# A change to a kernel

A Trainium2 kernel in Tile. Each change is traced through the code before it is run; then its result is given, and at the end why.

## The inputs

From the reference program:

~~~python
D_MODEL = 1024
BATCH = 1
SEQ = 256
DEPTH = 1
DEC_BATCH = 1
DEC_SEQ = 2048
PAST_LEN = 128
GRID_W = 64
WIN_ROWS = 8
WIN_COLS = 16
NA_HEADS = 8
NA_HEAD_DIM = D_MODEL // 16
NA_WIDTH = NA_HEADS * NA_HEAD_DIM
F_GROUPS = 8
F_GROUP_DIM = D_MODEL // 16
F_WIDTH = F_GROUPS * F_GROUP_DIM
MIX_WIDTH = NA_WIDTH + F_WIDTH
IN_WIDTH = 4 * NA_WIDTH + 2 * F_WIDTH
Q_BLOCK_COLS = 16
N_COL_BLOCKS = GRID_W // Q_BLOCK_COLS
K_SLAB_COLS = 2 * Q_BLOCK_COLS
RMS_EPS = 1e-6
NEG_INF = -1e30
kernel_name = 'hybrid_na_fourier_encoder'
_drawn_inputs = setup_inputs
def setup_inputs(seed: int = 0) -> dict:
    key = jax.random.key(seed)
    ks = jax.random.split(key, 12)
    f32 = jnp.float32
    nrm = lambda k, shp: jax.random.normal(k, shp, f32)
    return {
        'x_prompt': nrm(ks[0], (BATCH, SEQ, D_MODEL)),
        'x_sample': nrm(ks[1], (DEC_BATCH, DEC_SEQ, D_MODEL)),
        'w_in': nrm(ks[2], (DEPTH, D_MODEL, IN_WIDTH)) * D_MODEL ** -0.5,
        'rpb': nrm(ks[3], (DEPTH, NA_HEADS, 2 * WIN_ROWS - 1, 2 * WIN_COLS - 1)) * 0.5,
        'w_fourier': nrm(ks[4], (DEPTH, F_WIDTH, F_WIDTH)) * F_WIDTH ** -0.5,
        'b_fourier': nrm(ks[5], (DEPTH, F_WIDTH)) * 0.01,
        'g_pre': 1.0 + 0.1 * nrm(ks[6], (DEPTH, D_MODEL)),
        'g_na': 1.0 + 0.1 * nrm(ks[7], (DEPTH, NA_WIDTH)),
        'g_f': 1.0 + 0.1 * nrm(ks[8], (DEPTH, F_WIDTH)),
        'w_out': nrm(ks[9], (DEPTH, MIX_WIDTH, D_MODEL)) * MIX_WIDTH ** -0.5,
        'g_post': 1.0 + 0.1 * nrm(ks[10], (DEPTH, D_MODEL)),
    }
def setup_inputs(seed=0):
    import zlib
    import numpy as np
    out = dict(_drawn_inputs(seed))
    spreads = {}
    factors = {'b_fourier': 7.811}
    for name, (base, spread) in spreads.items():
        noise = np.random.default_rng([zlib.crc32(name.encode()), seed]).standard_normal(out[name].shape)
        drawn = base * np.exp(spread * noise) if base else spread * noise
        out[name] = __import__('jax').numpy.asarray(drawn.astype(out[name].dtype))
    for name, factor in factors.items():
        out[name] = (out[name] * factor).astype(out[name].dtype)
    return out
~~~

## The kernel

This version passes the check below. Parts that the changes do not touch are left out, as marked.

~~~python
from collections import deque
from contextlib import ExitStack
import numpy as np
import concourse.bacc as bacc
import concourse.bass as bass
import concourse.tile as tile
from concourse import mybir
from concourse.bass_utils import run_bass_kernel_spmd
F32 = mybir.dt.float32
F32R = mybir.dt.float32r
AF = mybir.ActivationFunctionType
ALU = mybir.AluOpType
PSUM = bass.MemoryType.PSUM
DRAM = bass.MemoryType.DRAM
TP, TS = 256, 2048
T = TP + TS
D = 1024
KC = 8
NA = 512
EPS = 1e-6
BIG = 1e30
NCOL = 1168
# ... lines 23 to 32 stand in the diff
WB = 2
SQ = 288
VB = 3
MAN = {mybir.EngineType.Activation, mybir.EngineType.DVE, mybir.EngineType.Pool, mybir.EngineType.SP}
def constants():
    c = {}
    c["ident"] = np.eye(128, dtype=np.float32)
    n1 = np.arange(128)
    f1 = np.zeros((128, 128))
# ... lines 42 to 48 left out
    for g in range(16):
        for kl in range(4):
            k1 = 4 * g + kl
            for k2 in range(16):
# ... lines 53 to 61 left out
                cb = 64 + ca
                r0 = (kl * 2) * 16 + n2
                r1 = (kl * 2 + 1) * 16 + n2
# ... lines 65 to 84 left out
    cs = np.zeros((128, 2, 64))
    c32 = np.zeros((128, 4, 96))
    for b in range(2):
        rows, cols = slice(64 * b, 64 * b + 64), slice(32 * b, 32 * b + 32)
        ang = 2 * np.pi * ((f[:, None] * sl[None, :]) % 64) / 64
        cs[rows, 0, cols] = np.cos(ang)
        cs[rows, 1, cols] = np.where(sl == 0, 0.0, np.sin(ang))
        for x in range(4):
            for r in range(3):
# ... lines 94 to 115 stand in the diff
def layout(inp):
    a = {}
    x = np.concatenate([inp["x_prompt"].reshape(TP, D), inp["x_sample"].reshape(TS, D)], 0)
    a["xn"] = x
    a["xt"] = x[:TP].reshape(4, 2, 32, KC, 128).transpose(1, 4, 3, 0, 2).reshape(2, 128, KC, 128)
    a["xs"] = x[TP:TP + 1024].reshape(4, 4, 2, 32, KC, 128).transpose(0, 2, 5, 4, 1, 3).reshape(8, 128, KC, 128)
    a["xm"] = np.concatenate([x[:TP].reshape(4, 2, 32, D).transpose(1, 0, 2, 3).reshape(2, 128, D),
                              x[TP:].reshape(2, 16, 2, 32, D).transpose(0, 2, 1, 3, 4).reshape(16, 128, D)])
    a["xq"] = x[TP:].reshape(2, 4, 4, 2, 32, 2, 4, 128).transpose(0, 5, 3, 7, 6, 1, 2, 4).reshape(2, 2, 2, 128, 4, 512)
    w = inp["w_in"][0].reshape(KC, 128, 6, 512)
    q, k, v, za, u, zf = [w[:, :, i] for i in range(6)]
    a["wv"] = v.reshape(2, 4, 128, 512).transpose(0, 2, 1, 3)
# ... lines 128 to 142 stand in the diff
    a["gmix"] = np.concatenate([inp["g_na"][0], inp["g_f"][0]]).reshape(8, 128).T
    a["wo"] = inp["w_out"][0].reshape(2, 4, 128, D)
    a["gpost"] = inp["g_post"][0].reshape(1, D)
    return {k: np.ascontiguousarray(v) for k, v in a.items()}
def pbc(ap, n=128):
    return bass.AP(tensor=ap.tensor, offset=ap.offset, ap=[[0, n]] + [list(d) for d in ap.ap[1:]])
def mm3(nc, out, lh, ll, rh, rl, first, last):
    nc.tensor.matmul(out, lh, rh, start=first, stop=False)
    nc.tensor.matmul(out, lh, rl, start=False, stop=False)
    nc.tensor.matmul(out, ll, rh, start=False, stop=last)
def build(tc, A, O):
    nc = tc.nc
    es = ExitStack()
    es.enter_context(tc.manual_schedule(engines={mybir.EngineType.PE}))
    cst = es.enter_context(tc.tile_pool(name="cst", bufs=1))
    dr = es.enter_context(tc.tile_pool(name="dr", bufs=1, space=DRAM))
# ... lines 159 to 165 stand in the diff
    vN, uN = [dr.tile([2, 32, 32, 512], F32, name=n) for n in ("vN", "uN")]
    sD = dr.tile([5, 128, 4, 512], F32, name="sD")
    xD = dr.tile([7, 128, 4, 512], F32, name="xD")
# ... lines 169 to 175 stand in the diff
    epst = cst.tile([128, 1], F32, name="epst")
    nc.vector.memset(epst, EPS)
    gpre = cst.tile([128, KC], F32, name="gpre")
    gmix = cst.tile([128, KC], F32, name="gmix")
    bfs = cst.tile([128, 4], F32, name="bfs")
    invt = cst.tile([128, 18], F32, name="invt")
# ... lines 182 to 188 stand in the diff
    hp = ph.enter_context(tc.tile_pool(name="hp", bufs=1))
    st = ph.enter_context(tc.tile_pool(name="st", bufs=2))
    ps = es.enter_context(tc.tile_pool(name="ps", bufs=3, space=PSUM))
    mmc = [0]
    def mmt(n):
        x = mmc[0] % 5 > 2
        mmc[0] += 1
        return ps.tile([128, n], F32, tag="t" if x else "a", name="mm", bufs=2 if x else 3)
    onesq = hp.tile([128, 128], F32, name="onesq")
    csm = hp.tile([128, 80], F32, name="csm")
    rmask = hp.tile([128, 48], F32, name="rmask")
# ... lines 200 to 202 left out
        return gp.tile(shape, dtype, tag="g", name=name)
# ... lines 204 to 211 left out
    wn = [0]
    def k8(dtype, name, shape=(128, 4, 512)):
        return hp.tile(list(shape), dtype, tag="k8", name=name, bufs=NK)
# ... lines 215 to 219 left out
    def split_w(m, src, ks=range(2)):
# ... lines 221 to 276 left out
    def spread_group(sg):
        ivp[sg] = [ps.tile([128, 512], F32, tag="b", name="iv", bufs=2) for b in range(2)]
        for b in range(2):
            spread(ivp[sg][b], 2 + 8 * sg + 4 * b, 4)
    def p_mm(m, c, kps):
# ... lines 282 to 284 left out
        for kk in range(2 * kps[0], 2 * kps[-1] + 2):
            mm3(nc, acc[m, c], xh_[:, kk], xl_[:, kk], W[m][kk][0], W[m][kk][1], kk == 0, kk == KC - 1)
    def vu_out(m, c):
# ... lines 288 to 290 left out
        nc.scalar.activation(o, acc.pop((m, c)), AF.Copy, scale=invt[:, x:x + 1])
        if s is not None:
            put_rows(m, 0, b, s, o)
# ... lines 294 to 303 stand in the diff
    VC = ((0, 0, 0, 24, 0), (1, 0, 8, 24, 0), (1, 1, 0, 8, 24), (2, 0, 24, 8, 0), (2, 1, 0, 24, 8), (3, 1, 8, 24, 0))
    def v_copy(i):
        x, b, c0, n, d0 = VC[i]
        nc.sync.dma_start(vD[x][:, d0:d0 + n], vN[b][:, c0:c0 + n])
# ... lines 308 to 332 left out
        for kh in range(2):
# ... lines 334 to 336 left out
    def n_scale(x, kh, b, ks=range(4)):
        v_ = nq[kh, b] if x is None else nq[x, kh, b]
        for k in ks if x is None else range(2):
            kk = 4 * kh + 2 * (x or 0) + k
# ... lines 341 to 361 left out
    def n_first(j):
        src = nq[((0, 0), (1, 0), (0, 0), (0, 1), "t3", (1, 0), (1, 1))[j]]
# ... lines 364 to 393 left out
    def op_split(j):
# ... lines 395 to 397 left out
        for x in range(2):
            src = r[x] if j < 2 else f_(r[x])
# ... lines 400 to 408 left out
    def vu(sg, S, hooks):
        seq = [(j, s) for j in range(3) for s in S]
# ... lines 411 to 450 left out
    def w_sums(i, last=False):
# ... lines 452 to 460 left out
    def a_split(i, j):
        x = ASRC[j]
        o = gt([128, 2, 4, 128], F32R, "wa")
        src = wr[i][x[0]][:, 4 * x[1]:4 * x[1] + 4] if type(x) is tuple else wo[i][:, x]
# ... lines 465 to 475 left out
    def b_raw(b):
        wh, wl = [gt(BS, F32R, "w" + x) for x in "hl"]
        src = wp_[b]
        if b < 12:
            nc.scalar.copy(wh, src)
            nc.vector.tensor_tensor(out=wl, in0=src, in1=wh.bitcast(F32), op=ALU.subtract)
        else:
            nc.scalar.activation(wh, src, AF.Copy, scale=-0.125)
            nc.vector.scalar_tensor_tensor(out=wl, in0=src, scalar=-0.125, in1=wh.bitcast(F32), op0=ALU.mult,
                                           op1=ALU.subtract)
# ... lines 486 to 511 stand in the diff
    nc.scalar.preload_act_table_set("natural_log_exp_and_others")
    nc.scalar.copy(warm, ones)
    f1 = st.tile([128, 128], F32, name="f1", bufs=1)
# ... lines 515 to 518 left out
    RV.extend(k8(F32, "rv") for x in range(2))
    RU.extend(k8(F32, "ru") for x in range(2))
# ... lines 521 to 532 left out
    for kp in range(4):
# ... lines 534 to 557 left out
    for kp in range(4):
# ... lines 559 to 576 left out
    for kp in range(4):
# ... lines 578 to 599 left out
    for c in range(3, 6):
# ... lines 601 to 608 left out
        if c == 4:
# ... lines 610 to 614 left out
            for k in range(KC):
                for t in range(2):
                    ts = slice(128 * t, 128 * t + 128)
# ... lines 618 to 633 left out
    for b in range(16):
        kind, blk = divmod(b, 4)
# ... lines 636 to 645 left out
        if b < 8:
            x, y = divmod(b, 2)
            n_scale(None, *divmod(x, 2)[::-1], range(2 * y, 2 * y + 2))
        elif b < 12:
# ... lines 650 to 653 left out
            op_split(b - 14)
        p = mmt(512)[:, :TP]
        wh, wl = wb.pop(b)
# ... lines 657 to 668 stand in the diff
            nc.sync.dma_start((kD if kind == 2 else qD)[blk, :, :TP], o)
    def call(f, *a):
        return lambda: f(*a)
# ... lines 672 to 681 stand in the diff
    for x in range(4, 7):
        at(3 * x - 12, n_first, x)
    for x in range(4):
# ... lines 685 to 703 left out
    for i in range(16):
        sg, pr = divmod(i, 8)
# ... lines 706 to 718 left out
        kind, blk = divmod(2 * pair(i), 4)
# ... lines 720 to 722 left out
            uu[name] = st.tile([128, 512], F32, tag="e", name=name, bufs=6)
            return uu[name]
        def dst(f, b):
# ... lines 726 to 738 stand in the diff
        def store(f):
            ts = slice(TP + 1024 * sg, TP + 1024 * sg + 1024)
            if kind < 2:
                silu_[0] = nc.scalar.activation(o[f], o[f], AF.Silu)
                nc.sync.dma_start(zD[kind, (blk + f) * 128:(blk + f) * 128 + 128, ts], o[f])
            else:
                nc.sync.dma_start((kD if kind == 2 else qD)[blk + f, :, ts], o[f])
        silu_ = [None]
        for j in range(7):
# ... lines 748 to 812 left out
            add = lambda o, u: nc.vector.tensor_tensor(out=e_(o), in0=uu[u], in1=p, op=ALU.add)
# ... lines 814 to 836 left out
    kp = es.enter_context(tc.tile_pool(name="kp", bufs=2, side="right"))
    tp = es.enter_context(tc.tile_pool(name="tp", bufs=1, side="right"))
    tp.tile([128, 8], F32, name="pad")
    jl = es.enter_context(tc.tile_pool(name="jl", bufs=3, side="right"))
# ... lines 841 to 843 left out
    ab = pf.enter_context(tc.tile_pool(name="ab", bufs=1))
    ptb = [ps.tile([128, 512], F32, tag="t", name="ptb", bufs=2) for i in range(2)]
# ... lines 846 to 848 left out
    sm = pg.enter_context(tc.tile_pool(name="smF", bufs=1))
# ... lines 850 to 860 left out
    AB = []
    for m in range(2):
        AB.append([ab.tile([128, 2, NCOL], F32R, name=f"ab{x}{m}") for x in "hl"])
    a32 = ab.tile([96, NCOL], F32R, name="a32")
    AC = [[x[:, c % 2] for x in AB[c // 2]] for c in range(4)]
    def split_ps(dh, dl, src, vec=False):
# ... lines 867 to 871 left out
        for out, cols in sts:
# ... lines 873 to 909 left out
    def pq32():
# ... lines 911 to 913 left out
        nc.scalar.copy(w32, p)
        nc.vector.tensor_tensor(out=w32[32:64], in0=p[32:64], in1=w32[32:64].bitcast(F32), op=ALU.subtract)
    for gq in range(4):
        for c in range(5):
            stage2(gq, zgs[gq], c)
        if gq == 2:
            pq(0)
# ... lines 921 to 1047 stand in the diff
        prep(g)
        prep_v(g)
    load_t(0, 1)
    wo1 = [[gt([128, 2, 512], F32R, "wo1") for c in range(4)] for n in range(2)]
    for n in range(2):
        for c in range(4):
            nc.sync.dma_start(wo1[n][c].bitcast(F32),
# ... lines 1055 to 1071 stand in the diff
        n = 386 if ti == 2 else 384
        cs = slice(384 * ti, 384 * ti + n)
        p1 = ps.tile([128, 512], F32, tag="a", name="py1")
        p2 = ps.tile([128, 512], F32, tag="b", name="py2", bufs=2)
        es_ = slice(e * 128, e * 128 + 128)
        for m, p in ((0, p1), (1, p2)):
            for c in range(2):
                mm3(nc, p[:, :n], PQ[m][0][:, c, es_], PQ[m][1][:, c, es_],
                    AB[m][0][:, c, cs], AB[m][1][:, c, cs], c == 0, m == 1 and c == 1)
# ... lines 1081 to 1083 left out
    def y_out(e, ti, p1, p2, n, f=None):
# ... lines 1085 to 1088 left out
        def comb(out, sl, op, view=None):
# ... lines 1090 to 1093 left out
        nk = 4 if ti == 2 else 6
# ... lines 1095 to 1128 left out
    for e in range(4):
        Y = sqy.tile([128, T], F32, tag="Y", name="Y", bufs=2)
        if e < 3:
# ... lines 1132 to 1141 left out
            for i in range(T // SQ if e < 2 else 1):
                ts = slice(i * SQ, i * SQ + SQ)
                if e == 0:
                    nc.scalar.activation(sqs[:, ts], Y[:, ts], AF.Square)
                elif e == 2:
                    sq = sm.tile([128, SQ], F32, tag="sqf", name="sqf", bufs=2)
                    nc.scalar.activation(sq[:, :TP], Y[:, :TP], AF.Square)
                    nc.gpsimd.tensor_tensor(out=sqs[:, :TP], in0=sqs[:, :TP], in1=sq[:, :TP], op=ALU.add)
                else:
                    sq = sm.tile([128, SQ], F32, tag="sqf", name="sqf", bufs=2)
# ... lines 1152 to 1155 left out
        py = y_mm(e, 2)
        scores(G[0])
        first_soft(G[0], lambda: y_out(e, 2, *py))
        py = y_mm(e, 0)
# ... lines 1160 to 1162 left out
        sq = sm.tile([128, SQ], F32, tag="sqf", name="sqf", bufs=2)
        y_out(e, 0, *py, lambda: (nc.scalar.copy(y0h[0], y0[:, 0]),
                                  nc.scalar.activation(sq[:, :TP], Y[:, :TP], AF.Square)))
        nc.vector.tensor_tensor(out=y0h[1], in0=y0[:, 0], in1=y0h[0].bitcast(F32), op=ALU.subtract)
        soft(G[0], 0)
        soft(G[0], 1)
        nc.sync.dma_start(y0[:, 0], yD[1, :, :, 128:256].rearrange("c p t -> p c t"))
        nc.sync.dma_start(y0[:, 1], zD[0, :, 128:256].rearrange("(c p) t -> p c t", p=128))
        scores(G[1])
# ... lines 1172 to 1178 stand in the diff
    pf.close()
    pt = ExitStack()
    jp = pt.enter_context(tc.tile_pool(name="jp", bufs=2))
    sm = pt.enter_context(tc.tile_pool(name="smA", bufs=2))
    ysq = sm.tile([128, T], F32, name="ysq", bufs=1)
    gpb = sm.tile([128, D], F32, name="gpb", bufs=1)
    V = nc.vector
    def rsq_ops(dst, ssum, n, scale):
# ... lines 1187 to 1189 left out
        V.tensor_scalar(s, ssum, -0.5 * scale, -0.5 * EPS, ALU.mult, ALU.add)
        def second():
            V.tensor_tensor(out=t, in0=y, in1=y, op=ALU.mult)
            V.tensor_tensor(out=t, in0=t, in1=s, op=ALU.mult)
            V.scalar_tensor_tensor(out=dst, in0=t, scalar=1.5, in1=y, op0=ALU.add, op1=ALU.mult)
        later.append(second)
    later = []
    def run_later():
# ... lines 1198 to 1204 stand in the diff
        d["raw"] = sm.tile([128, 4, 128], F32, tag="yr", name="yr", bufs=3)
        nc.sync.dma_start(d["raw"], yD[half, :, :, ts].rearrange("c p t -> p c t"))
        if half:
            d["z"] = sm.tile([128, 4, 128], F32, tag="yz", name="yz", bufs=1)
            nc.sync.dma_start(d["z"], zD[0, :, ts].rearrange("(c p) t -> p c t", p=128))
    def ys_mul(d):
        if d["half"]:
            nc.gpsimd.tensor_tensor(out=d["raw"], in0=d["raw"], in1=d["z"], op=ALU.mult)
# ... lines 1213 to 1222 left out
        V.tensor_tensor(out=d["l"], in0=d["raw"], in1=d["h"].bitcast(F32), op=ALU.subtract)
# ... lines 1224 to 1245 left out
    def f_evac(k):
# ... lines 1247 to 1255 left out
        else:
            V.tensor_scalar(o[:, ns], p, invf[:, t:t + 1], None, ALU.mult)
    def f_norm(ts):
        p = ps.tile([128, 18], F32, tag="c", name="pfn", bufs=1)
        for t in ts:
            nc.tensor.matmul(p[:, t:t + 1], sqs[:, t * 128:t * 128 + 128], ones, start=True, stop=True)
        ts = slice(ts[0], ts[-1] + 1)
        rsq_ops(invf[:, ts], p[:, ts], ts.stop - ts.start, 1.0 / 512)
# ... lines 1264 to 1278 stand in the diff
            else:
                V.tensor_copy(o[:z, h, :n], ptb[h][:z, :n])
        g["pt"] = g.get("pt", []) + [o]
    yt = {}
# ... lines 1283 to 1316 stand in the diff
           5: [(Y, 512, 1110)], 6: [(Y, 1110, 1708)], 7: [(Y, 1708, 2304)]}
    ftiles[0]["h"], ftiles[0]["l"] = y0h
    y_parts(ftiles[1])
    ftiles[1]["raw"], ftiles[1]["z"] = y0[:, 0], y0[:, 1]
    nc.sync.dma_start(yD[1, 3, :, TP:], Y[:, TP:])
    f_mm(0)
    transp(G[0], 0)
# ... lines 1324 to 1332 left out
    pv(G[0])
    ys_load(ftiles[2])
    prep_v(G[2])
    prep(G[4])
    for k in range(2, len(G) + 1):
        pr, i = divmod(k, 9)
# ... lines 1339 to 1353 stand in the diff
            wp = pt.enter_context(tc.tile_pool(name="wp", bufs=1, side="right"))
            WO.extend(wp.tile([128, 4, D], F32R, name="w0%d" % x) for x in range(2))
        if 24 <= k < 32:
# ... lines 1357 to 1371 left out
        if g:
# ... lines 1373 to 1380 left out
            if k in (32, 34):
                a_norm(atiles[:6] if k == 32 else atiles[6:10])
        else:
            a_mm(atiles[0], 0, range(6))
            a_norm(atiles[10:14])
        if f:
# ... lines 1387 to 1394 stand in the diff
        run_later()
        for v, x0, x1 in YSQ.get(k, []):
            nc.scalar.activation(v[:, x0:x1], v[:, x0:x1], AF.Square)
            V.tensor_tensor(out=sqs[:, x0:x1], in0=sqs[:, x0:x1], in1=v[:, x0:x1], op=ALU.add)
        if g:
            f_mm(k, range(6, 12))
        else:
            a_mm(atiles[0], 0, range(6, 12))
        if pr < 3 and i == 8:
# ... lines 1404 to 1411 stand in the diff
            f_evac(k)
        if f:
            pv(f)
        if k == 12:
            pq_.close()
        if k + 1 < len(G):
            prep_v(G[k + 1])
# ... lines 1419 to 1425 stand in the diff
            nc.sync.dma_start(d["xt"], A["xn"][d["t"] * 128:d["t"] * 128 + 128, :])
        if k == 32:
            ys_load(atiles[0])
        if k in (34, 35):
            ys_load(atiles[k - 33])
            of_load(atiles[k - 34])
        if k == 36:
            ys_split(atiles[1])
    def evac(d, p, ns, q):
        of, sa = d["of"], d["sa"]
        V.scalar_tensor_tensor(out=of[:, ns], in0=p, scalar=inva[:, d["i"]:d["i"] + 1], in1=of[:, ns],
                               op0=ALU.mult, op1=ALU.add)
# ... lines 1438 to 1485 left out
        V.tensor_tensor(out=og[:, 512:], in0=ptb[1], in1=d["of"][:, 512:], op=ALU.mult)
# ... lines 1487 to 1524 left out
def kernel(**inputs):
    arrays = {**layout({k: np.asarray(v) for k, v in inputs.items()}), **constants()}
    nc = bacc.Bacc("TRN2", target_bir_lowering=False, num_devices=1, dynamic_dma_scratch_size=1024)
    A = {k: nc.dram_tensor(k, v.shape, mybir.dt.from_np(v.dtype), kind="ExternalInput").ap()
# ... lines 1529 to 1535 left out
~~~

## The check

Each version is built for the chip and then run in the instruction-level simulator with its race detector on. The run must end, and the outputs must be finite and agree with the reference within bounds. A version can fail by a data race, a semaphore race, a deadlock, NaN or inf, wrong values, a read of memory that it has not written, or a refusal by the build. The simulator fills memory that was never written with NaN and refuses most reads of bytes that still belong to an earlier tile. Tile gives a tile its slot at its first write; tiles of one tag take their slots in the order in which the code first writes them, while other ready work may be reordered; a deadlock over slots is found when the kernel is built.

## Change 1, to the kernel above

~~~diff
--- before.py
+++ after.py
@@ -23,10 +23,11 @@
 NG = 13
 NK = 16
 BP = (3, 5)
-NR = (11, 15, 15, 12)
-K0 = (0, 4, 12, 20)
+HALF = ((0, 28), (4, 8), (12, 16), (20, 24))
 KW = (24, 32, 32, 24)
 KC0 = (0, 8, 24, 40)
+KP0 = (0, 8, 24, 32)
+ORD = ((0, 1, 2, 3, 4, 5, 6, 7, 8, 9, 10), (7, 8, 9, 10, 0, 1, 2, 3, 4, 5, 6))
 YB = 2
 NS = 2
 PB = 2
@@ -94,22 +95,23 @@
                 c32[rows, x, 32 * r + 4 * (2 * x + b)] = (-1.0) ** f
     c["cs"] = cs
     c["c32"] = c32
-    cm = np.zeros((128, 2, 40))
+    cm = np.zeros((128, 2, 32))
     cs_ = np.zeros((128, 80))
     rm = np.zeros((128, 48))
     for p in range(128):
+        half, i, qc = p // 64, p // 16 % 4, p % 16
         for b in range(2):
-            ws = min(max(32 * b + p % 32 - 8, 0), 48)
-            kc = 24 * b + np.arange(40)
+            cb = 2 * b + half
+            ws = min(max(16 * cb + qc - 8, 0), 48)
+            kc = KP0[cb] + np.arange(32)
             cm[p, b] = np.where((kc >= ws) & (kc < ws + 16), 0.0, BIG)
-        i, qc = divmod(p, 16)
         for cb, j in ((0, slice(0, 24)), (1, slice(24, 56)), (3, slice(56, 80))):
             ws = min(max(16 * cb + qc - 8, 0), 48)
             kc = KC0[cb] + np.arange(KW[cb])
             cs_[p, j] = np.where((kc >= ws) & (kc < ws + 16), 0.0, BIG)
-        for r0, j in ((max(i - 4, 0), np.arange(11)), (i, 11 + np.arange(15)), (min(i, 4), 26 + np.arange(12))):
-            rm[p, j] = np.where((j - j[0] >= r0) & (j - j[0] < r0 + 8), 0.0, BIG)
-    c["cmask"] = cm.reshape(128, 80)
+        j = np.array(ORD[half])
+        rm[p, :11] = np.where((j >= i) & (j < i + 8), 0.0, BIG)
+    c["cmask"] = cm.reshape(128, 64)
     c["csmask"] = cs_
     c["rmask"] = rm
     return {k: np.ascontiguousarray(v.astype(np.float32)) for k, v in c.items()}
@@ -128,15 +130,22 @@
     a["wu"] = u.reshape(4, 2, 128, 512).transpose(0, 2, 1, 3)
     a["wz"] = np.stack([m[:, :, h * 128:(h + 1) * 128].transpose(1, 0, 2) for m in (zf, za, k, q) for h in range(4)])
     rpb = inp["rpb"][0]
-    d = np.arange(40)[None, :] - np.arange(32)[:, None]
-    cols = np.clip(np.stack([d, d - 8]) + 15, 0, 30)
-    rows = np.arange(4)[None, :] - np.arange(4)[:, None] + 7
-    a["tp"] = rpb[:, rows[:, None, None, :, None], cols[None, :, :, None, :]].reshape(4, 2, 4, 2, 32, 4, 40) \
-        .transpose(0, 2, 4, 3, 1, 5, 6).reshape(4, 128, 640)
-    d = np.arange(32)[None, :] - np.arange(16)[:, None]
+    i, c = np.arange(4), np.arange(16)
+    rows = np.arange(4)[None, :] - i[:, None] + 7
+    tp = np.zeros((4, 2, 2, 4, 16, 2, 2, 4, 32), np.float32)
+    for b in range(2):
+        for half in range(2):
+            cb = 2 * b + half
+            cols = np.clip(KP0[cb] + np.arange(32)[None, :] - 16 * cb - c[:, None] + 15, 0, 30)
+            tp[:, 0, half, :, :, b] = rpb[:, rows[:, None, :, None], cols[None, :, None, :]] \
+                .reshape(4, 2, 4, 16, 4, 32).transpose(0, 2, 3, 1, 4, 5)
+    a["tp"] = tp[:, 0].reshape(4, 128, 512)
+    d = np.arange(32)[None, :] - c[:, None]
     cols = np.clip(np.concatenate([d[:, :24], d - 8, d[:, :24] - 8], 1) + 15, 0, 30)
-    rows = np.clip(np.arange(15)[None, :] - np.arange(8)[:, None] + 3, 0, 14)
-    a["tr"] = rpb[:, rows[:, None, :, None], cols[None, :, None, :]].reshape(8, 128, 1200)
+    rows = np.stack([np.concatenate([np.arange(8)[None, :] - i[:, None] + (7, 3)[half],
+                                     np.array(ORD[half])[None, :] - i[:, None] + 3], 1) for half in range(2)])
+    rows = np.clip(rows, 0, 14)
+    a["tr"] = rpb[:, rows[:, :, None, :, None], cols[None, None, :, None, :]].reshape(8, 128, 1520)
     a["wf"] = inp["w_fourier"][0].reshape(4, 128, 512).transpose(1, 0, 2)
     a["bf"] = inp["b_fourier"][0].reshape(4, 128).T
     a["gpre"] = inp["g_pre"][0].reshape(KC, 128).T
@@ -159,7 +168,7 @@
     qD = dr.tile([4, 128, T], F32, name="qD")
     kD = dr.tile([4, 128, T], F32, name="kD")
     vD = [dr.tile([32, w, 512], F32, name="vD%d" % i) for i, w in enumerate(KW)]
-    vP = dr.tile([2, 4, 40, 512], F32, name="vP")
+    vP = dr.tile([4, 4, 32, 512], F32, name="vP")
     zD = dr.tile([2, 512, T], F32, name="zD")
     ZD = dr.tile([128, 16, 512], F32, name="ZD")
     uD = dr.tile([TP, 512], F32, name="uD")
@@ -169,7 +178,7 @@
     oD = dr.tile([T, D], F32, name="oD")
     yD = dr.tile([2, 4, 128, T], F32, name="yD")
     woD = dr.tile([2, 2, 4, 128, D], F32, name="woD")
-    tD = [dr.tile([4, 128, 2, 80 * n], F32, name="tD%d" % n) for n in (11, 15, 12)]
+    tD = dr.tile([4, 128, 2, 1520], F32, name="tD")
     ident = cst.tile([128, 128], F32, name="ident")
     ones = cst.tile([128, 1], F32, name="ones")
     nc.vector.memset(ones, 1.0)
@@ -182,7 +191,7 @@
     invf = cst.tile([128, 18], F32, name="invf")
     inva = cst.tile([128, 18], F32, name="inva")
     dnyq = cst.tile([128, 2], F32, name="dnyq")
-    cm = cst.tile([128, 2, 40], F32, name="cm")
+    cm = cst.tile([128, 80], F32, name="cm")[:, :64].rearrange("p (b x) -> p b x", b=2)
     pf = ExitStack()
     gp = es.enter_context(tc.tile_pool(name="gp", bufs=NG))
     ph = ExitStack()
@@ -294,10 +303,11 @@
         elif m == "u":
             nc.sync.dma_start(uD[c * 128:c * 128 + 128, :], o)
         else:
+            nc.sync.dma_start(vP[3 * c].rearrange("r c e -> (r c) e"), o)
             for r in range(4):
-                nc.sync.dma_start(vP[c, r, 8 * c:8 * c + 32], o[32 * r:32 * r + 32])
-                x = 24 * (1 - c)
-                nc.sync.dma_start(vP[1 - c, r, 32 * c:32 * c + 8], o[32 * r + x:32 * r + x + 8])
+                for x in range(2):
+                    n, k0 = (24, 8 - 8 * c) if x == c else (8, 24 * (1 - c))
+                    nc.sync.dma_start(vP[1 + x, r, 24 * c if x == 0 else 8 * c:][:n], o[32 * r + k0:32 * r + k0 + n])
     def put_rows(m, sg, b, s, o):
         r = 16 * sg + 4 * s
         nc.sync.dma_start((vN if m == "v" else uN)[b, r:r + 4].rearrange("r c e -> (r c) e"), o)
@@ -486,26 +496,18 @@
         wb[b] = wh, wl
     mt = []
     def t_load(x):
-        mt.extend(k8(F32, "mt", (128, 2048)) for y in range(2))
-        nc.sync.dma_start(mt[0][:, :1200], A["tr"][x])
+        mt.append(k8(F32, "mt", (128, 2048)))
+        nc.sync.dma_start(mt[0][:, :1520], A["tr"][x])
     def t_mask(x, q):
-        rows = lambda a: a.rearrange("p (i x) -> p i x", x=80)
-        base, out = rows(mt[0][:, :1200]), rows(mt[1][:, :1840])
+        t = mt[0][:, :1520].rearrange("p (i x) -> p i x", x=80)
         if q == 0:
-            nc.vector.tensor_tensor(out=base, in0=csm.unsqueeze(1).to_broadcast([128, 15, 80]), in1=base,
-                                    op=ALU.subtract)
-            return
-        o, i, m0, n = ((out[:, :11], base[:, 4:], 0, 11), (out[:, 11:], base[:, :12], 26, 12), (base, base, 11, 15))[q - 1]
-        nc.gpsimd.tensor_tensor(out=o, in0=i, in1=rmask[:, m0:m0 + n].unsqueeze(2).to_broadcast([128, n, 80]),
-                                op=ALU.add)
-    def t_store(x, q):
+            nc.vector.tensor_tensor(out=t, in0=csm.unsqueeze(1).to_broadcast([128, 19, 80]), in1=t, op=ALU.subtract)
+        else:
+            nc.gpsimd.tensor_tensor(out=t[:, 8:], in0=t[:, 8:],
+                                    in1=rmask[:, :11].unsqueeze(2).to_broadcast([128, 11, 80]), op=ALU.add)
+    def t_store(x):
         pr, h = divmod(x, 2)
-        if q == 0:
-            nc.sync.dma_start(tD[0][pr][:, h], mt[1][:, :880])
-            nc.sync.dma_start(tD[2][pr][:, h], mt[1][:, 880:1840])
-        else:
-            nc.sync.dma_start(tD[1][pr][:, h], mt[0][:, :1200])
-            mt.clear()
+        nc.sync.dma_start(tD[pr][:, h], mt.pop()[:, :1520])
     man = ExitStack()
     man.enter_context(tc.manual_schedule(engines=MAN))
     warm = cst.tile([128, 1], F32, name="warm")
@@ -657,12 +659,16 @@
         for k in range(KC):
             mm3(nc, p, wh[:, k], wl[:, k], hp_[:, k], lp_[:, k], k == 0, k == KC - 1)
         o = st.tile([128, 256], F32, tag="f", name="f", bufs=3)
-        if kind % 2:
-            i, d = p, o
-        else:
-            i = p.rearrange("p (b r c) -> p b r c", b=2, c=32)
-            d = o.rearrange("p (r b c) -> p b r c", b=2, c=32)
-        nc.scalar.activation(d, i, AF.Silu if kind < 2 else AF.Copy)
+        if kind == 1:
+            v = [(o, p)]
+        elif kind == 3:
+            v = [(a[:, 128 * x:128 * x + 128] for a in (o, p)) for x in range(2)]
+            v = [(d.rearrange("p (x r c) -> p r x c", x=2, c=16), i.rearrange("p (r x c) -> p r x c", x=2, c=16))
+                 for d, i in v]
+        else:
+            v = [(o.rearrange("p (r b c) -> p b r c", b=2, c=32), p.rearrange("p (b r c) -> p b r c", b=2, c=32))]
+        for d, i in v:
+            nc.scalar.activation(d, i, AF.Silu if kind < 2 else AF.Copy)
         if kind < 2:
             nc.sync.dma_start(zD[kind, blk * 128:blk * 128 + 128, :TP], o)
         else:
@@ -672,10 +678,10 @@
     def t_step(x, j):
         if j == 0:
             t_load(x)
-        for q in {3: (0, 1), 4: (2,), 5: (3,)}.get(j, ()):
-            t_mask(x, q)
-        if j > 4:
-            t_store(x, j - 5)
+        if j in (3, 4):
+            t_mask(x, j - 3)
+        if j == 5:
+            t_store(x)
     hooks = {}
     def at(i, f, *a):
         hooks.setdefault(i, []).append(call(f, *a))
@@ -726,13 +732,13 @@
             if kind % 2 == 0:
                 return o[f].rearrange("p (x b c) -> p b x c", b=2, c=32)[:, b]
             if kind == 1:
-                return o[f].rearrange("p (a b j) -> p b a j", b=2, j=256)[:, b]
+                return o[f][:, 512 * b:512 * b + 512]
             return o[f].rearrange("p (y b x c) -> p y x b c", y=2, b=2, c=16)[:, b]
         def src(a):
             if kind % 2 == 0:
                 return a.rearrange("p (x c) -> p x c", c=32)
             if kind == 1:
-                return a.rearrange("p (a j) -> p a j", j=256)
+                return a
             return a.rearrange("p (x b c) -> p x b c", b=2, c=16)
         def comb(f, b, u, p, op=ALU.add):
             nc.vector.tensor_tensor(out=dst(f, b), in0=src(uu[u]), in1=src(p), op=op)
@@ -921,127 +927,127 @@
     pq(1)
     pq32()
     pg.close()
-    KQ = T // 4
     def load_k(pr):
-        kh = kp.tile([128, T], F32R, tag="kh", name="kh")
-        kl = kp.tile([128, T], F32R, tag="kl", name="kl")
-        return kh, kl
-    def fetch_k(kk, pr, x):
-        ts = slice(x * (T // 2), (x + 1) * (T // 2))
-        nc.sync.dma_start(kk[1][:, ts].bitcast(F32), kD[pr, :, ts])
-    def split_k(kk, x):
-        ts = slice(x * KQ, (x + 1) * KQ)
-        nc.scalar.copy(kk[0][:, ts], kk[1][:, ts].bitcast(F32))
-        nc.gpsimd.tensor_tensor(out=kk[1][:, ts], in0=kk[1][:, ts].bitcast(F32), in1=kk[0][:, ts].bitcast(F32),
-                                op=ALU.subtract)
+        k = KK[pr] = kp.tile([128, T], F32, tag="kh", name="kk")
+        for x in range(2):
+            ts = slice(x * (T // 2), (x + 1) * (T // 2))
+            nc.sync.dma_start(k[:, ts], kD[pr, :, ts])
+    KK = {}
     TB = {}
     def load_t(pr, kind):
         t = TB[pr, kind] = tp.tile([128, 2400], F32, tag="tb", name="tb", bufs=2)
         if kind == 0:
-            nc.sync.dma_start(t[:, :640], A["tp"][pr])
-            nc.sync.dma_start(t[:, 640:].rearrange("p (h x) -> p h x", h=2), tD[0][pr])
-        else:
-            n = 80 * (15, 12)[kind - 1]
-            nc.sync.dma_start(t[:, :2 * n].rearrange("p (h x) -> p h x", h=2), tD[kind][pr])
+            nc.sync.dma_start(t[:, :512], A["tp"][pr])
+            nc.sync.dma_start(t[:, 512:1792].rearrange("p (h x) -> p h x", h=2), tD[pr][:, :, :640])
+        else:
+            nc.sync.dma_start(t[:, :1760].rearrange("p (h x) -> p h x", h=2), tD[pr][:, :, 640:])
     def mask_p(pr):
-        v = TB[pr, 0][:, :640].rearrange("p (b x c) -> p b x c", b=2, c=40)
-        nc.gpsimd.tensor_tensor(out=v, in0=cm.unsqueeze(2).to_broadcast([128, 2, 8, 40]), in1=v, op=ALU.subtract)
+        v = TB[pr, 0][:, :512].rearrange("p (b x c) -> p b x c", b=2, c=32)
+        nc.gpsimd.tensor_tensor(out=v, in0=cm.unsqueeze(2).to_broadcast([128, 2, 8, 32]), in1=v, op=ALU.subtract)
     def group(pr, i):
         if i == 0:
-            return dict(pr=pr, R=None, ts=slice(0, TP), k0=0, nr=4, t=[(24 * b, 40) for b in range(2)])
+            return dict(pr=pr, R=None, ts=slice(0, TP), nr=4, kw=(32, 32))
         R, hc = divmod(i - 1, 2)
-        t0 = TP + 512 * R + 256 * hc
-        return dict(pr=pr, R=R, hc=hc, ts=slice(t0, t0 + 256), k0=4 + K0[R], nr=NR[R],
-                    t=[(KC0[2 * hc + b], KW[2 * hc + b]) for b in range(2)])
+        return dict(pr=pr, R=R, hc=hc, ts=slice(TP + 512 * R, TP + 512 * R + 512), nr=11 if R else 8,
+                    kw=KW[2 * hc:2 * hc + 2])
+    def halves(g):
+        a, b = HALF[g["R"]]
+        return [(0, 256, a)] if b == a + 4 and b % 16 else [(0, 128, a), (128, 128, b)]
     def prep(g):
-        pr, ts = g["pr"], g["ts"]
-        g["qh"] = jl.tile([128, 256], F32R, tag="qh", name="qh", bufs=4)
-        g["ql"] = jl.tile([128, 256], F32R, tag="ql", name="ql", bufs=4)
+        pr = g["pr"]
+        ql = g["q"] = jl.tile([128, 256], F32, tag="q", name="q", bufs=4)
         if g["R"] is None:
-            q = qD[pr, :, ts].rearrange("p (b x) -> p b x", b=2)
-        else:
-            sg, x = divmod(g["R"], 2)
-            t0 = TP + 1024 * sg + 512 * g["hc"]
-            q = qD[pr, :, t0:t0 + 512].rearrange("p (b x) -> p b x", b=2)[:, :, 128 * x:128 * x + 128]
-        nc.sync.dma_start(g["ql"].bitcast(F32).rearrange("p (b x) -> p b x", b=2), q)
+            nc.sync.dma_start(ql, qD[pr, :, :TP])
+            return
+        for x, n, r in halves(g):
+            t0 = TP + 1024 * (r // 16) + 512 * g["hc"]
+            q = qD[pr, :, t0:t0 + 512].rearrange("p (b x) -> p b x", b=2)[:, :, 16 * (r % 16):16 * (r % 16) + n // 2]
+            nc.sync.dma_start(ql.rearrange("p (b x) -> p b x", b=2)[:, :, x // 2:x // 2 + n // 2], q)
     def prep_v(g):
         cs = slice(g["pr"] * 128, g["pr"] * 128 + 128)
-        g["v"] = jl.tile([128, 7, 128], F32, tag="v", name="v", bufs=VB)
-        g["ch"], j = [], 0
-        for b, (c0, w) in enumerate(g["t"]):
-            n = g["nr"] * w
-            if g["R"] is None:
-                src = vP[b]
+        v = g["v"] = jl.tile([128, 8, 128], F32, tag="v", name="v", bufs=VB)
+        g["za"] = jl.tile([128, 256], F32, tag="za", name="za", bufs=VB)
+        g["ch"], g["pp"] = [], []
+        if g["R"] is None:
+            nc.sync.dma_start(v[:, :4], vP.rearrange("k r c e -> (r c) k e")[:, :, cs])
+            nc.sync.dma_start(g["za"], zD[1, cs, :TP])
+            for b in range(2):
+                g["ch"].append([(0, 128)])
+                g["pp"].append([(0, x, 128, 2 * b + x, True, True) for x in range(2)])
+            return
+        r0, r1 = HALF[g["R"]]
+        for b, w in enumerate(g["kw"]):
+            n = 4 * w
+            src = vD[2 * g["hc"] + b]
+            parts = ((0, 3, r0 - 4), (3, 1, r1 + 3)) if g["R"] else ((0, 2, 0), (2, 2, 24))
+            for j, m, r in parts:
+                nc.sync.dma_start(v[:n, 4 * b + j:4 * b + j + m],
+                                  src[r:r + 4 * m].rearrange("r c e -> (r c) e")[:, cs]
+                                  .rearrange("(j p) e -> p j e", p=n))
+            if g["R"]:
+                g["ch"].append([(0, n), (n, n), (2 * n, 3 * w)])
+                g["pp"].append([(1, None, n, 4 * b + 1, True, False), (2, None, 3 * w, 4 * b + 2, False, False),
+                                (0, 0, n, 4 * b, False, True), (0, 1, n, 4 * b + 3, False, True)])
             else:
-                src = vD[2 * g["hc"] + b][K0[g["R"]]:K0[g["R"]] + g["nr"]]
-            src = src.rearrange("r c e -> (r c) e")
-            m = -(-n // 128)
-            z = -(-n // m)
-            f = n // z
-            nc.sync.dma_start(g["v"][:z, j:j + f], src[:z * f, cs].rearrange("(j p) e -> p j e", p=z))
-            if n % z:
-                nc.sync.dma_start(g["v"][:n % z, j + f], src[z * f:, cs])
-            ch = [(z * x, min(z, n - z * x), j + x) for x in range(m)]
-            g["ch"].append(ch)
-            j += len(ch)
-        g["za"] = jl.tile([128, 256], F32, tag="za", name="za", bufs=VB)
-        nc.sync.dma_start(g["za"], zD[1, cs, g["ts"]])
-    def split_q(g):
-        qh, ql = g["qh"], g["ql"]
-        nc.scalar.copy(qh, ql.bitcast(F32))
-        nc.gpsimd.tensor_tensor(out=ql, in0=ql.bitcast(F32), in1=qh.bitcast(F32), op=ALU.subtract)
+                g["ch"].append([(0, n), (n, n)])
+                g["pp"].append([(j, x, n, 4 * b + 2 * x + j, j == 0, j == 1) for x in range(2) for j in range(2)])
+        for x, n, r in halves(g):
+            t0 = TP + 1024 * (r // 16) + 512 * g["hc"] + 32 * (r % 16)
+            nc.sync.dma_start(g["za"][:, x:x + n], zD[1, cs, t0:t0 + n])
     def scores(g):
         nr = g["nr"]
-        kk = [k.rearrange("p (r c) -> p r c", c=64) for k in KK[g["pr"]]]
+        kk = KK[g["pr"]].rearrange("p (r c) -> p r c", c=64)
         if "w" in g:
-            sp = [ps.tile([128, 480], F32, tag="c", name="s", bufs=1), *ptb,
-                  ps.tile([128, 480], F32, tag="a", name="s", bufs=3)]
-        else:
-            sp = [ps.tile([128, 480], F32, tag="b" if x == 3 else "a", name="s", bufs=2 if x == 3 else 3)
+            sp = [ps.tile([128, 352], F32, tag="c", name="s", bufs=1), *ptb,
+                  ps.tile([128, 352], F32, tag="a", name="s", bufs=3)]
+        else:
+            sp = [ps.tile([128, 352], F32, tag="b" if x == 3 else "a", name="s", bufs=2 if x == 3 else 3)
                   for x in range(4)]
-        for b, (c0, w) in enumerate(g["t"]):
-            for x in range(3):
-                q = g["ql" if x == 2 else "qh"]
+        R = g["R"]
+        for b, w in enumerate(g["kw"]):
+            if R is None:
+                seq = [(y, 0, 4, 0, KP0[2 * b + y]) for y in range(2)]
+            else:
+                c0, r = KC0[2 * g["hc"] + b], 4 + HALF[R][0] - 4 * (R > 0)
+                seq = [(0, r, 11, 0, c0), (1, r + 11, 4, 0, c0), (1, r + 4, 7, 4, c0)] if R else \
+                    [(y, r + 24 * y, 8, 0, c0) for y in range(2)]
+            for y, k, n, j, c0 in seq:
                 for h in range(2):
                     hs = slice(64 * h, 64 * h + 64)
-                    nc.tensor.matmul(sp[2 * b + h][:, :nr * w], q[hs, 128 * b:128 * b + 128],
-                                     kk[x == 1][hs, g["k0"]:g["k0"] + nr, c0:c0 + w], start=x == 0, stop=x == 2)
+                    nc.tensor.matmul(sp[2 * b + h][64 * y:64 * y + 64, j * w:(j + n) * w],
+                                     g["q"][hs, 128 * b + 64 * y:128 * b + 64 * y + 64],
+                                     kk[hs, k:k + n, c0:c0 + w], start=True, stop=True)
         g["s"] = sp
         if "w" in g:
             return
-        wide = [w == 32 or w == 40 and b for b, (c0, w) in enumerate(g["t"])]
-        g["w"] = [jp.tile([128, 2, 480 if x else 360], F32, tag="ww" if x else "wn", name="w", bufs=WB) for x in wide]
+        wide = [w == 32 and (g["R"] is not None or b) for b, w in enumerate(g["kw"])]
+        g["w"] = [jp.tile([128, 2, 352 if x else 264], F32, tag="ww" if x else "wn", name="w", bufs=WB) for x in wide]
         g["m"] = [jp.tile([128, 8], F32, tag="m", name="m", bufs=4) for b in range(2)]
     def rows(a, w):
         return a.rearrange("p (i x) -> p i x", x=w)
     def bias_max(g, b, h):
-        nr, w = g["nr"], g["t"][b][1]
+        nr, w = g["nr"], g["kw"][b]
         n = nr * w
         if g["R"] is None:
             tv = rows(TB[g["pr"], 0][:, (2 * b + h) * n:(2 * b + h) * n + n], w)
         else:
-            kind = (0, 1, 1, 2)[g["R"]]
-            x0 = (kind == 0) * 640 + h * nr * 80
+            x0 = (g["R"] == 0) * 512 + h * nr * 80
             c0 = (0, 24, 24, 56)[2 * g["hc"] + b]
-            tv = rows(TB[g["pr"], kind][:, x0:x0 + nr * 80], 80)[:, :, c0:c0 + w]
+            tv = rows(TB[g["pr"], int(g["R"] > 0)][:, x0:x0 + nr * 80], 80)[:, :, c0:c0 + w]
         nc.vector.tensor_tensor_reduce(out=rows(g["w"][b][:, h, :n], w), in0=rows(g["s"][2 * b + h][:, :n], w), in1=tv,
                                scale=1.0, scalar=3.0e38, op0=ALU.add, op1=ALU.min, accum_out=g["m"][b][:, h:h + 1])
     def exps(g, b, h):
-        w, m = g["w"][b][:, h, :g["nr"] * g["t"][b][1]], g["m"][b]
+        w, m = g["w"][b][:, h, :g["nr"] * g["kw"][b]], g["m"][b]
         nc.scalar.activation(w, w, AF.Exp, bias=m[:, h:h + 1], scale=-1.0, accum_out=m[:, 2 + h:3 + h])
     def soft(g, b):
         m = g["m"][b]
         nc.vector.reciprocal(m[:, 4:6], m[:, 2:4])
         for h in range(2):
-            w = g["w"][b][:, h, :g["nr"] * g["t"][b][1]]
+            w = g["w"][b][:, h, :g["nr"] * g["kw"][b]]
             nc.gpsimd.tensor_scalar(w, w, m[:, 4 + h:5 + h], 1.0, ALU.mult, ALU.mult)
     G = [group(pr, i) for pr in range(4) for i in range(9)]
-    sc = load_k(0)
-    KK = {0: load_k(0)}
-    for x in range(2):
-        fetch_k(KK[0], 0, x)
-    for x in range(4):
-        split_k(KK[0], x)
+    sc = kp.tile([128, T], F32, tag="kl", name="sc", bufs=1)
+    load_k(0)
     load_t(0, 0)
     mask_p(0)
     for g in G[:2]:
@@ -1055,17 +1061,15 @@
                               woD[1, :, c, :, n * 512:n * 512 + 512].rearrange("x p d -> p x d"))
     prep(G[2])
     prep(G[3])
-    for g in G[:2]:
-        split_q(g)
     pg = ExitStack()
     sm = pg.enter_context(tc.tile_pool(name="smY", bufs=2))
     sqy = pq_.enter_context(tc.tile_pool(name="sqy", bufs=1, side="right"))
     y0 = sqy.tile([128, 2, 4, 128], F32, name="y0")
-    for t, (g, x) in enumerate(zip(G, (0, 640))):
+    for t, (g, x) in enumerate(zip(G, (0, 512))):
         g["w"] = []
-        for c0, w in g["t"]:
+        for w in g["kw"]:
             n = 2 * g["nr"] * w
-            g["w"].append(sc[0][:, x:x + n].bitcast(F32).rearrange("p (h x) -> p h x", h=2))
+            g["w"].append(sc[:, x:x + n].rearrange("p (h x) -> p h x", h=2))
             x += n
         g["m"] = [sqy.tile([128, 8], F32, name="m%d%d" % (t, b)) for b in range(2)]
     def y_mm(e, ti):
@@ -1172,7 +1176,6 @@
         py = y_mm(e, 1)
         first_soft(G[1])
         nc.vector.tensor_tensor(out=sqs[:, :TP], in0=sqs[:, :TP], in1=sq[:, :TP], op=ALU.add)
-        split_q(G[2])
         soft(G[1], 0)
         y_out(e, 1, *py)
     pg.close()
@@ -1198,7 +1201,7 @@
         while later:
             later.pop(0)()
     ftiles = [{"t": t, "half": 1} for t in range(18)]
-    atiles = [{"t": t, "half": 0, "i": t} for t in range(18)]
+    atiles = [{"t": t, "half": 0, "i": i} for i, t in enumerate((0, 1, 2, 3, 16, 17, *range(4, 16)))]
     def ys_load(d):
         t, half = d["t"], d["half"]
         ts = slice(t * 128, t * 128 + 128)
@@ -1264,15 +1267,15 @@
     def a_norm(ds):
         p = ps.tile([128, 128], F32, tag="c", name="pna", bufs=1)
         for j, d in enumerate(ds):
-            nc.tensor.matmul(p[:, j:j + 1], ysq[:, d["t"] * 128:d["t"] * 128 + 128], ones, start=True, stop=True)
+            nc.tensor.matmul(p[:, j:j + 1], ysq[:, d["i"] * 128:d["i"] * 128 + 128], ones, start=True, stop=True)
         n = len(ds)
         rsq_ops(inva[:, ds[0]["i"]:ds[0]["i"] + n], p[:, :n], n, 1.0 / 512)
     def transp(g, b):
         ch = g["ch"][b]
         n, z = len(ch) * 128, ch[0][1]
-        o = jp.tile([128, 2, 512], F32, tag="pt", name="pt", bufs=PB)
+        o = jp.tile([128, 2, 384], F32, tag="pt", name="pt", bufs=PB)
         for h in range(2):
-            for j, (c0, nk, v) in enumerate(ch):
+            for j, (c0, nk) in enumerate(ch):
                 nc.tensor.transpose(ptb[h][:nk, j * 128:j * 128 + 128], g["w"][b][:, h, c0:c0 + nk], ident)
             if h == 0:
                 nc.scalar.copy(o[:z, h, :n], ptb[h][:z, :n])
@@ -1283,34 +1286,46 @@
     def pv(g):
         pr, R = g["pr"], g["R"]
         p = ps.tile([128, 2, 128], F32, tag="c", name="pv", bufs=1)
-        for b, ch in enumerate(g["ch"]):
-            for j, (c0, nk, v) in enumerate(ch):
+        for b, pp in enumerate(g["pp"]):
+            for j, y, nk, v, first, last in pp:
+                o = slice(0, 128) if y is None else slice(64 * y, 64 * y + 64)
                 for h in range(2):
                     hs = slice(64 * h, 64 * h + 64)
-                    nc.tensor.matmul(p[hs, b], g["v"][:nk, v, hs], g["pt"][b][:nk, h, j * 128:j * 128 + 128],
-                                     start=j == 0, stop=j == len(ch) - 1)
+                    nc.tensor.matmul(p[hs, b, o], g["v"][:nk, v, hs], g["pt"][b][:nk, h, j * 128 + o.start:j * 128 + o.stop],
+                                     start=first, stop=last)
+        ts = g["ts"]
         if R is None:
-            ts, hc, c = slice(0, TP), 0, 32
-            za = g["za"].rearrange("p (b r c) -> p b r c", b=2, c=32)
-            view = lambda a: a.rearrange("p (r b c) -> p b r c", b=2, c=32)
-        else:
-            ts, hc, c = slice(TP + 512 * R, TP + 512 * R + 512), g["hc"], 16
+            hc = 0
+            za = g["za"].rearrange("p (b r x c) -> p b x r c", b=2, x=2, c=16)
+            view = lambda a: a.rearrange("p (r b x c) -> p b x r c", b=2, x=2, c=16)
+            cut = lambda a: a.rearrange("p b (x r c) -> p b x r c", x=2, c=16)
+            cuts = lambda a: [a[:, b] for b in range(2)]
+        else:
+            cuts = lambda a: [a]
+            hc = g["hc"]
             za = g["za"].rearrange("p (r b c) -> p b r c", b=2, c=16)
             view = lambda a: a.rearrange("p (r x b c) -> p x b r c", x=2, b=2, c=16)[:, hc]
-        p4 = p.rearrange("p b (r c) -> p b r c", c=c)
+            cut = lambda a: a.rearrange("p b (r c) -> p b r c", c=16)
+        p4 = cut(p)
+        both = lambda f, *a: [f(*x) for x in zip(*(cuts(y) for y in a))]
         if hc == 0:
             yt[0] = jp.tile([128, 512], F32, tag="y", name="y", bufs=YB)
         y = yt[0][:, :ts.stop - ts.start]
-        V.tensor_tensor(out=view(y), in0=p4, in1=za, op=ALU.mult)
+        both(lambda o, i, z: V.tensor_tensor(out=o, in0=i, in1=z, op=ALU.mult), view(y), p4, za)
         if pr == 0:
-            nc.scalar.activation(view(ysq[:, ts]), p4, AF.Square)
+            both(lambda o, i: nc.scalar.activation(o, i, AF.Square), view(ysq[:, ts]), p4)
         else:
             sq = jp.tile([128, 256], F32, tag="sqa", name="sqa", bufs=2)
-            s4 = sq.rearrange("p (b r c) -> p b r c", b=2, c=c)
-            nc.scalar.activation(s4, p4, AF.Square)
-            nc.gpsimd.tensor_tensor(out=view(ysq[:, ts]), in0=view(ysq[:, ts]), in1=s4, op=ALU.add)
+            s4 = cut(sq.rearrange("p (b x) -> p b x", b=2))
+            nc.scalar.activation(sq, p.rearrange("p b x -> p (b x)"), AF.Square)
+            both(lambda o, i: nc.gpsimd.tensor_tensor(out=o, in0=o, in1=i, op=ALU.add), view(ysq[:, ts]), s4)
         if R is None or hc:
-            nc.sync.dma_start(yD[0, pr, :, ts], y)
+            if R == 0:
+                for x, r in enumerate(HALF[0]):
+                    nc.sync.dma_start(yD[0, pr, :, TP + 64 * r:TP + 64 * r + 256], y[:, 256 * x:256 * x + 256])
+            else:
+                t0 = 0 if R is None else TP + 64 * HALF[R][0]
+                nc.sync.dma_start(yD[0, pr, :, t0:t0 + y.shape[1]], y)
     WO = []
     NT = {4: range(2, 4), 8: range(4, 8), 10: range(8, 13), 12: range(13, 18)}
     YSQ = {2: [(Y2, 256, 512), (Y2, 512, 1024)], 3: [(Y, 256, 512), (Y2, 1024, 1664)], 4: [(Y2, 1664, 2304)],
@@ -1339,15 +1354,11 @@
         g, f = G[k] if k < len(G) else None, G[k - 1] if k else None
         if pr < 3:
             if i == 3:
-                KK[pr + 1] = load_k(pr + 1)
-                for x in range(2):
-                    fetch_k(KK[pr + 1], pr + 1, x)
-            if i == 7:
+                load_k(pr + 1)
+            if i == 5:
                 load_t(pr + 1, 0)
         if 0 < pr < 4 and i == 0:
             load_t(pr, 1)
-        if pr < 4 and i == 3:
-            load_t(pr, 2)
         if k == 9:
             nc.sync.dma_start(gpb, pbc(A["gpost"]))
         if k == 23:
@@ -1387,8 +1398,6 @@
             transp(f, 1)
         if g:
             soft(g, 1)
-            if k + 1 < len(G):
-                split_q(G[k + 1])
             if k == 2:
                 ys_mul(ftiles[x])
                 ys_load(ftiles[x + 1])
@@ -1404,8 +1413,6 @@
             mask_p(pr + 1)
         if k % 2 and x < 18:
             ys_split(ftiles[x])
-        if pr < 3 and i in (5, 6, 7, 8):
-            split_k(KK[pr + 1], i - 5)
         if k == 34:
             ys_split(atiles[0])
         if g:
@@ -1419,7 +1426,7 @@
         if k + 3 < len(G):
             prep(G[k + 3])
         if k == 28:
-            xk = [kp.tile([128, T], F32, tag=x, name="xk") for x in ("kh", "kl")]
+            xk = [kp.tile([128, T], F32, tag=x, name="xk", bufs=n) for x, n in (("kh", 2), ("kl", 1))]
         if 32 <= k < 36:
             x, d = k - 32, atiles[k - 32]
             d["xt"] = xk[x // 2][:, x % 2 * D:x % 2 * D + D]
~~~

### Trace

1. Hunks in order.
   - Constants: `HALF`, `KP0` and `ORD` replace `NR` and `K0`.
   - Masks: `cmask` becomes 64 wide; `rm` uses 11 columns per half.
   - `layout`: `tp` becomes [4,128,512] and `tr` [8,128,1520].
   - DRAM: `vP` [4,4,32,512], a single `tD` [4,128,2,1520].
   - SBUF: `cm` is a 64-column view of an 80-column tile.
   - `vu_out` stores into `vP`.
   - `t_load/t_mask/t_store`: one `k8` tile instead of two.
   - Prompt projection loop: the evacuation into `o` (tag "f") by `v` pairs.
   - `t_step` hook indices; `dst`/`src` for kind 1.
   - Attention: F32 `kk` and `q`, `prep`, `prep_v`, `scores` in 64-partition halves, `bias_max`; `sc` moves to tag "kl" with one buffer.
   - The weights beside `y0`, `split_q` removed, `atiles` order, `transp` width 384, `pv`, the `yD` stores, the main-loop hooks, and `xk`.

2. Tables. For R=0 the half rows are `(7, 3)[half]`. Half 0 has query i and key a, giving a-i+7. Half 1 has query 28+i and key 24+a, giving a-i+3. For R>0, query 4+i against key j gives j-i+3, through `ORD`. The index shapes broadcast to (8,2,4,16,19,80), which is 8x128x1520. For `tp`, `tp[:, 0, half, :, :, b]` has shape (4,4,16,2,4,32), and the transpose (0,2,3,1,4,5) of (4,2,4,16,4,32) gives the same. `tp[:, 0]` holds 4x128x512 elements. These agree.

3. `vP`. For c=0: `vP[0]` takes columns 0..31. x=0 gives n=24, k0=8, destination 0, which is columns 8..31 of `vP[1]`. x=1 gives n=8, k0=24, destination 0, which is columns 24..31 of `vP[2]`. For c=1: `vP[3]` takes 32..63; x=0 gives n=8, k0=0, destination 24; x=1 gives n=24, k0=0, destination 8. All 32 positions of each of the four blocks are filled, matching `KP0` = 0, 8, 24, 32.

4. `t_mask` and `tD`. 1520 = 19x80. DVE covers all 19 rows at j=3, Pool adds `rmask[:, :11]` to rows 8..18 at j=4, and `mt.pop()` at j=5 empties the list. `load_t` kind 0 reads 2x640 into 512..1791; kind 1 reads 2x880 = 1760, inside 2400. `bias_max` offsets 512+640h and 880h match. The lines that load `cm` and `rmask` are left out.

5. Prompt projection, kind 3 (b = 12..15), which produces q. The new lines are
   `v = [(a[:, 128 * x:128 * x + 128] for a in (o, p)) for x in range(2)]`
   and then `for d, i in v`, which unpacks each element. The intent is x=0 for columns 0..127 and x=1 for 128..255. Which x does each element hold?
   The inner parentheses are a generator expression, not a tuple. Python evaluates only its first iterable `(o, p)` at creation; the body `a[:, 128 * x:...]` runs when the generator is consumed. Consumption happens in the second statement, after the list comprehension has run to its end. Both generators share the comprehension's one variable x, whose value is then 1.

6. By hand for b=12. The first generator yields `o[:, 128:256]` and `p[:, 128:256]`; the second yields the same pair. Unpacking succeeds because each yields exactly two items, and the rearranges are legal on 128 columns. The loop `for d, i in v: nc.scalar.activation(d, i, ... AF.Copy)` therefore writes `o[:, 128:256]` twice and never writes `o[:, 0:128]`.
   The DMA that follows, `nc.sync.dma_start((kD if kind == 2 else qD)[blk, :, :TP], o)`, reads all 256 columns.
   Does some other line fill the first half? `o` is a fresh `st.tile([128, 256], F32, tag="f", ..., bufs=3)` made just before, and between the tile and the DMA only that activation loop stands. Before the change one activation covered all 256 columns.

7. What the read meets. Tag "f" has three slots; by b=12 the same loop has put twelve tiles through them. The slot holds an earlier tile's bytes in columns 0..127, those of b=9. A slot given to a new tile does not lend it the old contents: the simulator refuses most reads of bytes that still belong to an earlier tile. The fault is met on every schedule, at the first q block, and well before attention uses `qD`.
   Kinds 0, 1 and 2 use plain lists of tuples covering the full `o`, so blocks 0..11 are unaffected.

8. `scores`. R=1: r=4; half 0 takes kk rows 4..14, half 1 rows 15..18 and then 8..14, which follows `ORD[1]`. R=3: r=20, with the last row 34 below 36. R=0: rows 4..11 and 28..35. The matmul outputs for h=0 and h=1 go to separate PSUM tiles, so the two row tiles do not share a bank. The second `start=True` in half 1 covers other columns; as the Trainium skill's PSUM page states, it clears bits and leaves data, so the first 4w columns survive.

9. `prep_v` and `pv`. For R>0, v indices 0..2 hold rows r0-4..r0+7 and index 3 holds r1+3..r1+6. Half 1's leading chunk is rows r0+7..r0+10, which is index 3; chunk 1 is index 1 for both halves, and chunk 2 has 3w rows of index 2. The first matmul, with `None`, starts all 128 columns; the later ones have `start=False`, and each half stops once. For R=0, indices 4b+2x+j hold rows 0..7 and 24..31. For R=0 the groups run one after another within a quadrant; for R>0 one start per b opens both halves, and the next b starts after their last matmul, so no open sum loses its bits.

10. Remaining places. `kp` now holds two "kh" buffers and one "kl", three of 9216 bytes against four before. `xk` first writes its "kl" tile at k=34, after `sc`'s use as `g["w"]` of G[0] and G[1] has ended. `a_norm` indexes `ysq` by `d["i"]`, and `atiles` maps positions 2, 3, 4, 5 to tokens 2, 3, 16, 17, that is rows 0..3 and 28..31: the R=0 block order. `yD` is stored in true token order by `HALF`. No fault shows here.

11. Weighing. The rows and columns of the attention relayout agree by hand. The late-bound x leaves half of every prompt q tile unwritten, and the DMA to `qD` reads it. No printed line suggests an earlier refusal by the build. The forecast is a refused read of bytes this tile never wrote, at b=12. Wrong values would be the outcome only if stale bytes were let through.

Verdict before the run: it reads memory that it has not written, or goes out of bounds (chance of passing: 3 in 100).

### Result

The version read memory that it had not written, or went out of bounds.

~~~text
RuntimeError: Attempt to read data for sbuf tensor f_1211 (id: 161) accessed memory that's potentially conflicting with
  - f_1101 (line 661, 
~~~

## Why change 1 failed

Another version passed the same check. Against the failing version:

~~~diff
--- before.py
+++ after.py
@@ -662,9 +662,8 @@
         if kind == 1:
             v = [(o, p)]
         elif kind == 3:
-            v = [(a[:, 128 * x:128 * x + 128] for a in (o, p)) for x in range(2)]
-            v = [(d.rearrange("p (x r c) -> p r x c", x=2, c=16), i.rearrange("p (r x c) -> p r x c", x=2, c=16))
-                 for d, i in v]
+            v = [(o[:, 128 * x:128 * x + 128].rearrange("p (x r c) -> p r x c", x=2, c=16),
+                  p[:, 128 * x:128 * x + 128].rearrange("p (r x c) -> p r x c", x=2, c=16)) for x in range(2)]
         else:
             v = [(o.rearrange("p (r b c) -> p b r c", b=2, c=32), p.rearrange("p (b r c) -> p b r c", b=2, c=32))]
         for d, i in v:
@@ -987,7 +986,7 @@
             if g["R"]:
                 g["ch"].append([(0, n), (n, n), (2 * n, 3 * w)])
                 g["pp"].append([(1, None, n, 4 * b + 1, True, False), (2, None, 3 * w, 4 * b + 2, False, False),
-                                (0, 0, n, 4 * b, False, True), (0, 1, n, 4 * b + 3, False, True)])
+                                (0, 0, n, 4 * b, False, False), (0, 1, n, 4 * b + 3, False, True)])
             else:
                 g["ch"].append([(0, n), (n, n)])
                 g["pp"].append([(j, x, n, 4 * b + 2 * x + j, j == 0, j == 1) for x in range(2) for j in range(2)])
~~~

The fault is a late-bound loop variable in the `kind == 3` branch. The parentheses in `v = [(a[:, 128 * x:128 * x + 128] for a in (o, p)) for x in range(2)]` make generators, not tuples. Each body runs only when the second statement unpacks it, after the comprehension has finished with x = 1.

Both pairs are therefore `o[:, 128:256]` and `p[:, 128:256]`. The activation loop writes columns 128..255 twice and columns 0..127 of `o` never. The `dma_start` into `qD[blk, :, :TP]` then reads all 256 columns. The rule that decides this is Python's deferred evaluation of a generator body, read from the code. The check's refusal of bytes that belong to an earlier tile turns it into the message.

The message names `f_1211` as the tile read and `f_1101` as the conflicting earlier tile of tag "f". That `f_1211` belongs to b = 12 is likely, since it is the first block of kind 3; the message does not print b.

The repair slices `o` and `p` directly inside the comprehension, so x is 0 and then 1 and both halves are written. That is a cure of the reported fault. The passing version also differs in `prep_v`: the last flag of `(0, 0, n, 4 * b, False, True)`, the `stop` of a matmul in `pv`, becomes False. That line does not touch tag "f", so it is no part of the reported fault; the runs shown do not tell whether it was needed to pass. A chip would be harmed: by the code, the first half of each prompt q block in `qD` would be whatever the slot held before. No chip run shows it.

The trace in hindsight. The forecast was right. Steps 5 and 6 decided it: the generator's body runs with x = 1, and the DMA reads 256 columns of which 128 were written. The message settles that the read is refused over an earlier tile of tag "f". In step 7 the block numbers b = 12 and b = 9 are inferences from loop order and the three buffers; the message prints neither. Step 4 left the loading of `cm` and `rmask` unchecked, because those lines are left out. The attention steps 8 to 10 are not tested by this result, because the run stopped earlier. Step 9 accepted one stop for each half when R>0, and the passing version keeps only the stop of half 1; this neither confirms nor refutes step 9.

To carry over. When one full-tile write is split into sliced writes built by a comprehension, check that each slice is evaluated while its loop variable still holds that value, and that the slices together cover every column the following DMA reads.
